# Two-layer network of attention, Fourier, expert and chunked RWKV stages

A Trainium2 kernel in Tile, and a series of changes to it. Each change is traced through the code, then its result is given.

The kernel runs a first block of attention mixers and a feed-forward part, then a Fourier layer with routed experts, then an RWKV stage with experts over 256 tokens. In the RWKV stage `rwkv_group` splits 256 tokens into four chunks of 64, forms products on TensorE in PSUM, inverts triangular chunk blocks in `rwkv_inverse`, and carries a state from chunk to chunk scaled by `pc`. ScalarE and VectorE evacuate and scale the results into SBUF tiles of the pool `gp`, and GpSimd multiplies some tiles there. Tile derives semaphores from the reads and writes of tiles, and tags with a fixed `bufs` count reuse a slot only after all accessors of the earlier tile are done.

## The kernel

This version passes the check below. Parts that the changes do not touch are left out, as marked.

~~~python
import math
from contextlib import ExitStack
import concourse.bass as bass
import concourse.tile as tile
from concourse import mybir
F32 = mybir.dt.float32
F32R = mybir.dt.float32r
BF16 = mybir.dt.bfloat16
U32 = mybir.dt.uint32
AF = mybir.ActivationFunctionType
OP = mybir.AluOpType
AX = mybir.AxisListType
PSUM = bass.MemoryType.PSUM
DRAM = bass.MemoryType.DRAM
T = 256
D = 1024
FF = 2816
EPS = 1e-6
NEG = -1e30
NB = {"g": 2, "uv": 3, "st": 4, "nal": 3, "bz": 1, "oh": 3, "rh": 3, "mh": 10, "pk": 4, "rr": 3, "c1": 0, "c2": 0, "c3": 0, "mk": 0, "mc": 0, "bt": 0, "fq": 2, "rt": 2, "ra": 3, "rb": 8, "fz": 1, "rc": 12, "fh": 1, "fl": 3, "aw": 2, "ff": 1, "fe": 0, "fx": 0, "fat": 0, "r1": 4, "h1": 4, "wu": 3, "nat": 3, "lb": 4, "lk": 1, "li": 2, "z": 2, "xi": 1, "bdm": 2, "ar": 2, "pf": 2, "pp": 3, "ou": 2, "lv": 1, "rows": 1, "tr": 1}
TRN = "pp"
PB = {"acc": 4, "mm": 3, "tr": 1, "at": 3, "py": 1}
NBZ, NW, NZ = 2, 1, 2
SCRATCH = {"x": (T, D), "ada": (2, 2, 6 * D), "rows": (12, 512), "rk": (8, 128, 5, T), "rv": (4, 128, D), "cc": (4, 128, 128)}
def make_constants(np):
    f32 = np.float32
    c = {}
    c["ident"] = np.eye(128, dtype=f32)
    c["flip"] = np.ascontiguousarray(np.eye(128, dtype=f32)[::-1])
    rows = np.repeat(np.arange(T // 64), 64).astype(f32)
    cols = np.tile(np.arange(64), T // 64).astype(f32)
    freqs = (f32(10000.0) ** (-np.arange(0, 32, 2, dtype=f32) / f32(32))).astype(f32)
    tabs = []
    for fn, sign in ((np.cos, 1.0), (np.sin, -1.0)):
        r, k = fn(rows[:, None] * freqs), fn(cols[:, None] * freqs)
        tabs.append(np.concatenate([sign * r, r, sign * k, k], axis=1))
    c["rope"] = np.stack(tabs, 1).astype(f32)
    rel = np.arange(512) - 255
    n = np.abs(rel)
    bucket = np.where(n < 8, n, 8 + sum((n >= b).astype(int) for b in (12, 16, 23, 32, 46, 64, 91)))
    bucket = bucket + np.where(rel > 0, 16, 0)
    c["bucket"] = (bucket[None, :] == np.arange(32)[:, None]).astype(f32)
    wm = np.zeros((12, 512), f32)
    wm[:8, n > 128] = NEG
    c["wmask"] = wm
    ang = 2.0 * np.pi * ((np.arange(T)[:, None] * np.arange(T)[None, :]) % T) / T
    c["dft"] = (np.concatenate([np.cos(ang[:, :129]), -np.sin(ang[:, 1:128]), np.cos(ang), np.sin(ang)], 1) / 16.0).astype(f32)
    r = np.arange(16)
    c["blk"] = np.repeat(np.eye(16, dtype=f32)[:, :, None], 32, 2)
    c["blk4"] = np.repeat((r[:, None] % 4 == np.arange(4)[None, :]).astype(f32)[:, :, None], 32, 2)
    c["grpsel"] = (r[:, None] // 4 == np.arange(4)[None, :]).astype(f32)
    p = np.arange(128)
    before = p[:, None] < p[None, :]
    same = p[:, None] // 64 == p[None, :] // 64
    tri, msk, m16 = [], [], []
    for b in (before, before.T):
        incl = b | (p[:, None] == p[None, :])
        tri.append((incl & same) * (-0.5 * math.exp(-0.5)))
        msk.append(np.tile(np.concatenate([b[:64, :64], incl[:64, :64]], 1), (2, 1)))
        m16.append(np.stack([(b & (p[:, None] // 16 != p[None, :] // 16))[i, i // 32 * 32:][:32] for i in p]))
    c["tri"] = np.stack(tri, 1).astype(f32)
    c["msk"] = np.stack(msk, 1).astype(f32)
    c["m16"] = np.stack(m16, 1).astype(f32)
    c["hsel"] = (p[:, None] % 32 // 16 == np.arange(2)[None, :]).astype(f32)
    c["id16"] = (p[:, None] % 16 == np.arange(16)[None, :]).astype(f32)
    c["eye2"] = (p[:, None] % 64 == np.arange(64)[None, :]).astype(f32)
    c["hsum"] = (p[:, None] // 64 == np.arange(32)[None, :]).astype(f32)
    c["hback"] = np.stack([(p[:, None] - 32 * b == p[None, :] // 64) for b in range(4)], 1).astype(f32)
    c["halfsel"] = (p[:, None] // 64 == np.arange(2)[None, :]).astype(f32)
    c["iota"] = np.tile(np.arange(T, dtype=f32), (128, 1))
    c["tok"] = (np.arange(128)[:, None] + 128 * np.arange(2)[None, :]).astype(f32)
    return c
class Net:
    def __init__(self, nc, tc, ins, out, scratch):
        self.nc, self.tc, self.i, self.out, self.scratch = nc, tc, ins, out, scratch
    def load(self, src, shape):
        ring = self.ring
        if isinstance(ring, list):
            (a, na), (b, nb) = ring
            self.turn += 1
            ring = a if self.turn * na % (na + nb) < na else b
        t = ring.tile([128] + shape, F32, name="raw")
        self.nc.sync.dma_start(t, src)
        return t
    def split(self, raw):
        out = []
        n = raw.shape[1]
        for c in range(0, n, n // 2):
            r = raw[:, c:c + n // 2]
            hi = self.hl.tile(list(r.shape), F32R, name="whi")
            lo = self.hl.tile(list(r.shape), F32R, name="wlo")
            self.nc.scalar.activation(hi, r, AF.Copy)
            self.nc.vector.tensor_sub(lo, r, hi.bitcast(F32))
            out += [(hi[:, k], lo[:, k]) for k in range(n // 2)]
        return out
    def mm3(self, out, lh, rh, start, stop):
        for j, (a, b) in enumerate(((0, 0), (1, 0), (0, 1))):
            self.nc.tensor.matmul(out, lh[a], rh[b], start=start and j == 0, stop=stop and j == 2)
    def mm(self, out, lhsT, rhs, start=True, stop=True):
        self.nc.tensor.matmul(out, lhsT, rhs, start=start, stop=stop)
    def tr(self, out, in_):
        n = in_.shape[0]
        self.nc.tensor.transpose(out, in_, self.ident[:n, :n])
    def rsqrt(self, out, in_, scale, eps):
        nc = self.nc
        nc.vector.tensor_scalar(out, in_, scale, eps, op0=OP.mult, op1=OP.add)
        nc.scalar.activation(out, out, AF.Sqrt)
        nc.vector.reciprocal(out, out)
    def rstat(self, x):
        rs = []
        for t in range(2):
            junk = self.small.tile([128, D], BF16, name="junk", bufs=1)
            ss = self.small.tile([128, 1], F32, name="ss")
            r = self.small.tile([128, 1], F32, name="rms")
            self.nc.scalar.activation(junk, x[t], AF.Square, accum_out=ss)
            self.rsqrt(r, ss, 1.0 / D, EPS)
            rs.append(r)
        return rs
    def feature_vec(self, src, name, n=8):
        t = self.small.tile([128, n], F32, name=name)
        self.nc.gpsimd.dma_start(t, src.rearrange("(k p) -> p k", p=128))
        return t
    def bcast(self, src, n, name):
        t = self.small.tile([128, n], F32, name=name)
        self.nc.gpsimd.dma_start(t, bass.AP(tensor=src.tensor, offset=src.offset, ap=[[0, 128], [1, n]]))
        return t
    def xT(self, x, g, tag="acc"):
        nc = self.nc
        hi = self.hp.tile([128, 8, T], F32R, name="hTh")
        lo = self.hp.tile([128, 8, T], F32R, name="hTl")
        for k2 in range(4):
            p = self.ps.tile([128, 2, T], F32, name=tag, bufs=PB[tag])
# ... lines 133 to 143 left out
    def halves_T(self, tiles, n, scale=None):
        nc = self.nc
        hi = self.act.tile([128, n, T], F32R, name="pTh", bufs=4 // n)
        lo = self.act.tile([128, n, T], F32R, name="pTl", bufs=4 // n)
        for t in range(2):
            p = self.ps.tile([128, n, 128], F32, name="tr", bufs=PB["tr"])
            for k in range(n):
                self.tr(p[:, k], tiles[t][:, k * 128:(k + 1) * 128])
            sl = slice(t * 128, (t + 1) * 128)
            nc.scalar.activation(hi[:, :, sl], p, AF.Copy)
            nc.vector.tensor_sub(lo[:, :, sl], p, hi[:, :, sl].bitcast(F32))
        return hi, lo
    def dense(self, hT, src, K, n0, n1, evac):
        for n in range(n0, n1):
            pt = [self.ps.tile([128, 512], F32, name="mm", bufs=PB["mm"]) for _ in range(2)]
# ... lines 159 to 170 left out
    def ffn(self, x, g, win, wout):
# ... lines 172 to 175 left out
        acc = [[self.ps.tile([128, 512], F32, name="acc", bufs=PB["acc"]) for _ in range(2)] for _ in range(2)]
        for f in range(11):
            pt = [self.ps.tile([128, 2, 256], F32, name="mm", bufs=PB["mm"]) for _ in range(2)]
            for kh in range(2):
                raw = self.ring.tile([128, 4, 2, 256], F32, name="raw")
# ... lines 181 to 191 left out
            for t in range(2):
                sl = self.act.tile([128, 256], F32, name="sl")
                h = self.act.tile([128, 256], F32, name="hd")
# ... lines 195 to 211 left out
    def bias_table(self):
        nc, i = self.nc, self.i
        tb = self.bias
        raw = self.ring.tile([128, 2048], F32, name="raw")
        oh, wm, rows, flip = raw[:32, :512], raw[:12, 512:1024], raw[:12, 1024:1536], raw[:, 1536:1664]
        tab = self.small.tile([32, 12], F32, name="tab")
# ... lines 218 to 221 left out
        p = self.ps.tile([12, 512], F32, name="mm", bufs=PB["mm"])
# ... lines 223 to 227 left out
        for h in range(0, 12, 4):
            rev = self.ring.tile([128, 4, 384], F32, name="raw")
# ... lines 230 to 232 left out
            for n in range(3):
                p = self.ps.tile([128, 512], F32, name="mm", bufs=PB["mm"])
                self.mm(p, flip, a[:, n * 512:(n + 1) * 512])
                nc.scalar.copy(b[:, h * 384 + n * 512:][:, :512], p)
    def attend(self, t, qT, js, half, kT, bias, sink, sums):
        nc = self.nc
        sl = slice(half * 64, (half + 1) * 64)
        p = self.ps.tile([128, 2, T], F32, name="at", bufs=PB["at"])
        for a, j in enumerate(js):
            self.mm(p[:, a], qT[sl, j, t * 128:(t + 1) * 128], kT[sl])
        e = self.act.tile([128, 2, T], F32, name="b2k", bufs=6)
        nm = self.small.tile([128, 2], F32, name="nm")
# ... lines 245 to 247 left out
        else:
            src = self.act.tile([128, 2, T], F32, name="b2k", bufs=6)
# ... lines 250 to 257 left out
    def probs_T(self, e):
        p = self.ps.tile([128, 2, 2, 128], F32, name="at", bufs=PB["at"])
        for i in range(2):
            for c in range(2):
                self.tr(p[:, i, c], e[:, i, c * 128:(c + 1) * 128])
        o = self.act.tile([128, 2, 2, 128], F32, name="b2k", bufs=6)
        self.copy(o, p)
        return o
    _flip = 0
    def copy(self, o, p):
        self._flip ^= 1
        if self._flip:
            self.nc.scalar.copy(o, p)
        else:
            self.nc.vector.tensor_copy(o, p)
    def mixer(self, x, l):
# ... lines 274 to 278 left out
        for t in range(2):
            r = self.small.tile([128, 1], F32, name="rmsh")
# ... lines 281 to 283 left out
        qkv = [[self.qp.tile([128, 512], F32, name="qkv", bufs=10) for _ in range(5)] for _ in range(2)]
        def put(t, n, p):
            nc.scalar.activation(qkv[t][n], p, AF.Copy, scale=rs[t])
# ... lines 287 to 289 left out
        for n in range(3):
            yn = y[n](l, qkv)
            gate = [self.qp.tile([128, 1024], F32, name="gate", bufs=4) for _ in range(2)]
            def put_gate(t, c, p):
                nc.scalar.activation(gate[t][:, (c - 5 - 2 * n) * 512:][:, :512], p, AF.Tanh, scale=rh[t])
            self.dense(hT, win, D, 5 + 2 * n, 7 + 2 * n, put_gate)
            yT = self.halves_T(yn, 4)
            def put_branch(t, c, p):
                gs = gate[t][:, c * 512:(c + 1) * 512]
                nc.vector.scalar_tensor_tensor(gs, gs, 1.0, p, op0=OP.add, op1=OP.mult)
                if n:
                    ms = merged[t][:, c * 512:(c + 1) * 512]
                    nc.gpsimd.tensor_add(ms, ms, gs)
# ... lines 303 to 306 left out
        def put_x(t, c, p):
            xs = x[t][:, c * 512:(c + 1) * 512]
            nc.vector.scalar_tensor_tensor(xs, p, 0.5, xs, op0=OP.mult, op1=OP.add)
        self.dense(mT, i["w_out"][l], D, 0, 2, put_x)
    def pair_T(self, views, name, n):
        o = self.qp.tile([128, n, T], F32, name=name)
        for t in range(2):
            p = self.ps.tile([128, n, 128], F32, name="at", bufs=PB["at"])
            for j in range(n):
                self.tr(p[:, j], views(t, j))
            self.copy(o[:, :, t * 128:(t + 1) * 128], p)
        return o
    def mixer_a(self, l, qkv):
# ... lines 320 to 323 left out
        for t in range(2):
            q, kv = qkv[t][0], qkv[t][1]
            tabs = {}
            for nm, gn, sc in (("q", qg, 0.125), ("k", kg, 1.0)):
                tb = self.small.tile([128, 2, 64], F32, name="rt" + nm)
# ... lines 329 to 335 left out
            o = self.act.tile([128, 640], F32, name="ro", bufs=1)
            po = self.act.tile([128, 640], F32, name="po")
            for nm, src, dst, h in (("q", q, o[:, :512], 8), ("k", kv[:, :128], o[:, 512:], 2)):
                sq = self.act.tile([128, 512], F32, name="b2k", bufs=6)
                v = lambda a: a.rearrange("p (h d) -> p h d", d=64)
                nc.gpsimd.tensor_mul(sq[:, :h * 64], src, src)
                r = self.small.tile([128, 8], F32, name="rq")
                nc.vector.tensor_reduce(r[:, :h], v(sq[:, :h * 64]), axis=AX.X, op=OP.add)
                self.rsqrt(r[:, :h], r[:, :h], 1.0 / 64, EPS)
                n = self.act.tile([128, 512], F32, name="b2k", bufs=6)
# ... lines 346 to 349 left out
                s2 = self.act.tile([128, 512], F32, name="b2k", bufs=6)
# ... lines 351 to 364 left out
    def attn_ab(self, qT, kT, v, bias, sink):
        nc = self.nc
        ys = []
        for t in range(2):
            sums = self.small.tile([128, 8], F32, name="sums")
            es = []
            if sink is not None:
                snk = self.small.tile([128, 8], F32, name="snk")
            py = self.ps.tile([128, 8, 64], F32, name="py", bufs=PB["py"])
# ... lines 374 to 392 left out
            y = self.act.tile([128, 512], F32, name="y", bufs=2)
# ... lines 394 to 396 left out
    def mixer_b(self, l, qkv):
# ... lines 398 to 400 left out
        for t in range(2):
            o = self.act.tile([128, 512], F32, name="b2k", bufs=6)
# ... lines 403 to 409 left out
    def mixer_c(self, l, qkv):
        nc, i = self.nc, self.i
        linit = 0.8 - 0.6 * math.exp(-0.3 * l)
        ex = self.small.tile([128, 2], F32, name="lex")
# ... lines 414 to 419 left out
        nlam = self.small.tile([128, 1], F32, name="nlam")
# ... lines 421 to 425 left out
        for t in range(2):
            o = self.act.tile([128, 512], F32, name="b2k", bufs=6)
# ... lines 428 to 432 left out
        for t in range(2):
            py = self.ps.tile([128, 4, 128], F32, name="py", bufs=PB["py"])
            for h2 in range(2):
                at = self.act.tile([128, 2, T], F32, name="b2k", bufs=6)
                b = [self.bias[:, 8 + 2 * h2 + a, 128 - 128 * t:][:, :T] for a in range(2)]
                sums = self.small.tile([128, 2, 2], F32, name="sumc")
# ... lines 439 to 451 left out
            y = self.act.tile([128, 512], F32, name="y", bufs=2)
            yv = y.rearrange("p (h d) -> p h d", d=128)
            sq = self.act.tile([128, 4, 128], F32, name="b2k", bufs=6)
            nc.scalar.activation(sq, py, AF.Square)
            r = self.small.tile([128, 4], F32, name="rc")
# ... lines 457 to 462 left out
    def first_block(self, x):
        nc, i = self.nc, self.i
        with ExitStack() as es:
            pool = lambda name, bufs, e=es, **k: e.enter_context(self.tc.tile_pool(name=name, bufs=bufs, reuse_waits="tile", **k))
# ... lines 467 to 475 left out
            self.bias = b1.tile([128, 12, 384], F32, name="bias")
            self.rope = []
            for t in range(2):
                r = b1.tile([128, 2, 64], F32, name=f"rope{t}")
# ... lines 480 to 494 left out
    def final_norm(self, x, g, dst=None):
        nc = self.nc
        rs = self.rstat(x)
        with self.tc.tile_pool(name="fn", bufs=1) as fp:
            gb = fp.tile([128, D], F32, name="gb")
            nc.gpsimd.dma_start(gb, bass.AP(tensor=g.tensor, offset=g.offset, ap=[[0, 128], [1, D]]))
            for t in range(2):
                nc.vector.scalar_tensor_tensor(x[t], x[t], rs[t], gb, op0=OP.mult, op1=OP.mult)
                if dst is not None:
                    nc.sync.dma_start(dst[t * 128:(t + 1) * 128], x[t])
    def ada_work(self, pool):
        nc, i = self.nc, self.i
        self.mods = {}
        cT = pool.tile([128, 8, 32], F32, name="cT")
# ... lines 509 to 511 left out
        for l in range(2):
            res = pool.tile([128, 12, 128], F32, name="ares")
# ... lines 514 to 518 left out
            for n in range(12):
                p = self.ps.tile([128, 512], F32, name="mm", bufs=PB["mm"])
                for kh in range(2):
                    raw = self.aring.tile([128, 4, 512], F32, name="araw")
# ... lines 523 to 543 left out
    def ada_row(self, l, m, r, pool, bufs=2):
        o = pool.tile([128, D], F32, name="gB", bufs=bufs)
        src = self.scratch["ada"][l, r, m * D:(m + 1) * D]
        self.nc.sync.dma_start(o, bass.AP(tensor=src.tensor, offset=src.offset, ap=[[0, 128], [1, D]]))
        return o
    def normed(self, x, pool, name="xn", bufs=2):
        rs = self.rstat(x)
        xn = [pool.tile([128, D], F32, name=name, bufs=bufs) for _ in range(2)]
        for t in range(2):
            self.nc.vector.tensor_scalar(xn[t], x[t], rs[t], None, op0=OP.mult)
        return xn
    def fourier_T(self, r, x, fa, dft):
# ... lines 556 to 558 left out
        hi = self.hp.tile([128, 8, T], F32R, name="hTh")
        lo = self.hp.tile([128, 8, T], F32R, name="hTl")
        for g in range(4):
            y = fa.tile([128, 2, T], F32, name="fy", bufs=2)
            p = self.ps.tile([128, 2, T], F32, name="fq", bufs=NB["fq"])
# ... lines 564 to 572 left out
            p = self.ps.tile([128, 2, T], F32, name="fq", bufs=NB["fq"])
# ... lines 574 to 577 left out
            z = fa.tile([128, 2, T], F32, name="fz", bufs=NB["fz"])
            nc.scalar.copy(z, p)
            v = fa.tile([128, 2, T], F32, name="fv", bufs=NB["fz"])
# ... lines 581 to 586 left out
    def fourier_out(self, hT, x, gB):
        nc = self.nc
        def put(t, n, p):
            cs = slice(n * 512, (n + 1) * 512)
            tmp = self.act.tile([128, 512], F32, name="tmp")
            nc.vector.tensor_mul(tmp, p, gB[:, cs])
            nc.vector.tensor_add(x[t][:, cs], x[t][:, cs], tmp)
        self.dense(hT, self.i["fnet_wo_2"][0], D, 0, 2, put)
    def route_tables(self, pool):
        w = {}
        for nm, shape in (("blk", [16, 512]), ("blk4", [16, 128]), ("grpsel", [16, 4]), ("tok", [128, 2]), ("iota", [128, T])):
            w[nm] = pool.tile(shape, F32, name=nm)
# ... lines 599 to 602 left out
        ones = pool.tile([16, 128], F32, name="ones16")
        self.nc.vector.memset(ones, 1.0)
        w["ones"] = pool.tile([16, 128], F32R, name="ones16r")
        self.nc.vector.tensor_copy(w["ones"], ones)
        return w
    def router(self, pool, l, r, name, tmp):
        nc = self.nc
        s, a = self.mods[l, 1, r]
        rt = pool.tile([128, 8, 16], F32, name="rt" + name)
        nc.scalar.dma_start(rt, self.i["moe_router_2"][l].rearrange("(k p) e -> p k e", p=128))
        sb = tmp.tile([128, 8, 128], F32, name="sb", bufs=1)
        nc.gpsimd.tensor_copy(sb, s[:, :, None].to_broadcast([128, 8, 128]))
        p = self.ps.tile([128, 16], F32, name="tr", bufs=PB["tr"])
        for k in range(8):
            self.mm(p, sb[:, k], rt[:, k], k == 0, k == 7)
        c = pool.tile([128, 16], F32, name="rc" + name)
# ... lines 619 to 621 left out
    def route(self, l, r, x, tp, tb, router, xs, gt):
# ... lines 623 to 625 left out
        xT = [tp.tile([128, 4, T], F32, name="b4", bufs=2) for _ in range(2)]
        for k2 in range(4):
            p = self.ps.tile([128, 2, T], F32, name="rt", bufs=NB["rt"])
# ... lines 629 to 634 left out
        p = self.ps.tile([128, 2, 16], F32, name="tr", bufs=PB["tr"])
# ... lines 636 to 638 left out
        av = tp.tile([128, 2, 16], F32, name="aff")
        nm = self.small.tile([128, 2], F32, name="rnm")
# ... lines 641 to 649 left out
        at = tp.tile([16, T], F32, name="affT")
        p = self.ps.tile([16, T], F32, name="tr", bufs=PB["tr"])
# ... lines 652 to 654 left out
        vals = tp.tile([16, 32], F32, name="vals")
        idx = tp.tile([16, 32], U32, name="idx")
# ... lines 657 to 662 left out
        idf = tp.tile([16, 32], F32, name="idf")
        nc.vector.tensor_copy(idf, idx)
        bd = tp.tile([16, 512], F32R, name="bd")
        ohp = self.ps.tile([128, 512], F32, name="rt", bufs=NB["rt"])
# ... lines 667 to 672 left out
        for t in range(2):
            h = tp.tile([128, D], F32R, name="b4", bufs=2)
            lo = tp.tile([128, D], F32R, name="xnl", bufs=2)
# ... lines 676 to 678 left out
        oh = [tp.tile([128, 512], F32R, name="oh", bufs=2) for _ in range(2)]
        for e in range(0, 16, 8):
# ... lines 681 to 683 left out
            for k2 in range(4):
                p = self.ps.tile([128, 2, T], F32, name="rt", bufs=NB["rt"])
# ... lines 686 to 696 left out
        g4 = tp.tile([16, 2, 128], F32, name="g4")
        p = self.ps.tile([128, 2, 4], F32, name="tr", bufs=PB["tr"])
# ... lines 699 to 703 left out
    def first_layer(self, parts):
        nc, i, far = self.nc, self.i, self.far
        xs2 = (self.x, self.ctx)
        with ExitStack() as es, ExitStack() as right:
            pool = lambda name, bufs, e=es, **k: e.enter_context(self.tc.tile_pool(name=name, bufs=bufs, reuse_waits="tile", **k))
# ... lines 709 to 713 left out
            if "m0" in parts:
                xs = mp.tile([128, 8, 16, 64], F32, name="xs")
                gt = [mp.tile([128, 2, 4], F32, name=f"gt{r}") for r in range(2)]
                tb = self.route_tables(mp)
            with ExitStack() as e2:
                tp = pool("tp", 1, e2)
                if "f" in parts:
                    with ExitStack() as er:
                        fb = pool("fb", 1, er, side="right")
                        bo = fb.tile([128, D], F32, name="bo")
# ... lines 724 to 727 left out
                        with ExitStack() as ea:
                            fa = pool("fa", 1, ea)
                            dft = fa.tile([128, 2, 768], F32, name="dft")
                            nc.scalar.dma_start(dft, i["c_dft"].rearrange("(c p) n -> p c n", p=128))
                            gB, hT = {}, {}
                            def transform(r):
                                gB[r] = self.ada_row(0, 2, r, fb)
                                hT[r] = self.fourier_T(r, xs2[r], fa, dft)
                            def add_bias(r):
                                for t in range(2):
                                    tmp = fb.tile([128, D], F32, name="bog", bufs=1)
                                    nc.gpsimd.tensor_mul(tmp, bo, gB[r])
                                    nc.gpsimd.tensor_add(xs2[r][t], xs2[r][t], tmp)
# ... lines 741 to 757 left out
    def experts(self, l, streams, xs, gt, iota, mp):
        nc, i = self.nc, self.i
        ns = len(streams)
        M = 32 * ns
# ... lines 762 to 766 left out
        for e in range(16):
            ps = []
            for m in (wg, wu):
                p = self.ps.tile([128, 512], F32, name="mm", bufs=PB["mm"])[:, :w]
# ... lines 771 to 777 left out
            h = mp.tile([128, 512], F32, name="hid", bufs=2)[:, :w]
            nc.scalar.activation(h, ps[0], AF.Silu)
            nc.vector.tensor_mul(h, h, ps[1])
            p = self.ps.tile([128, 4, 128], F32, name="tr", bufs=PB["tr"])
            for q in range(nq):
                self.tr(p[:, q], h[:, q * 128:(q + 1) * 128])
            hT = mp.tile([128, 4, 128], F32, name="hidT", bufs=2)
            nc.vector.tensor_copy(hT[:, :nq], p[:, :nq])
            py = self.ps.tile([128, 512], F32, name="mm", bufs=PB["mm"])[:, :w]
# ... lines 787 to 795 left out
            if s0 == 0:
                stg = [mp.tile([128, D], F32, name=f"stg{r}", bufs=2) for r in range(ns)]
# ... lines 798 to 804 left out
            for r, x in enumerate(streams):
                ot = mp.tile([128, T], F32, name="ot", bufs=2)
                nc.vector.tensor_scalar(ot, iota, gt[r][:, 0, n:n + 1], gt[r][:, 1, n:n + 1],
                                        op0=OP.is_equal, op1=OP.mult)
                for t in range(2):
                    for hh in range(2):
                        cs = slice(hh * 512, (hh + 1) * 512)
                        p = self.ps.tile([128, 512], F32, name="rt", bufs=NB["rt"])
                        self.mm(p, ot[:, t * 128:(t + 1) * 128], stg[r][:, cs])
                        nc.vector.tensor_add(x[t][:, cs], x[t][:, cs], p)
    def bank(self, pool, srcs, name, tag="tr"):
        nc = self.nc
        rows = pool.tile([128, 128], F32, name="brows", bufs=1)
# ... lines 818 to 823 left out
        p = self.ps.tile([128, 512], F32, name=tag, bufs=PB[tag])
        self.tr(p[:, :n0], rows[:n0])
        t = pool.tile([128, n0], F32, name=name)
        nc.vector.tensor_copy(t, p[:, :n0])
        return [t[:, z] for z in out]
    def cp(self, eng, out, in_):
        if eng == 0:
            self.nc.gpsimd.tensor_scalar(out, in_, 1.0, None, op0=OP.mult)
        elif eng == 1:
            self.nc.vector.tensor_copy(out, in_)
        else:
            self.nc.scalar.copy(out, in_)
    def pmul(self, out, a, b):
        self.nc.gpsimd.tensor_mul(out, a, b)
    def rwkv(self, es, experts):
        nc, i = self.nc, self.i
        pool = lambda name, bufs, **k: es.enter_context(self.tc.tile_pool(name=name, bufs=bufs, reuse_waits="tile", **k))
# ... lines 841 to 843 left out
        for nm, shape in (("eye2", [128, 64]), ("halfsel", [128, 2])):
            w[nm] = rp.tile(shape, F32, name=nm)
# ... lines 846 to 849 left out
        w["a0h"] = rp.tile([128, 16], F32, name="a0h")
        nc.vector.tensor_scalar(w["a0h"], w["a0"], 0.5, None, op0=OP.mult)
        w["ka2"] = rp.tile([128, 8], F32, name="ka2")
        nc.vector.tensor_scalar(w["ka2"], w["ka"], -1.0, 2.0, op0=OP.mult, op1=OP.add)
        w["rkh"] = rp.tile([128, 8, 2], F32, name="rkh")
        for q in range(2):
            nc.vector.tensor_scalar(w["rkh"][:, :, q], w["rk"], 0.5, w["halfsel"][:, q:q + 1], op0=OP.mult, op1=OP.mult)
        w["nln2"] = rp.tile([128, 1], F32, name="nln2")
        nc.vector.memset(w["nln2"], -math.log(2.0))
        w["bonus"] = rp.tile([128, 2, 16], F32, name="bonus")
        self.put_rows(self.scratch["x"], self.x)
        with ExitStack() as es1:
            jp = es1.enter_context(self.tc.tile_pool(name="jp", bufs=1, reuse_waits="tile"))
            self.hl = es1.enter_context(self.tc.tile_pool(name="hl", bufs=NB["rh"], reuse_waits="tile"))
            self.ring = es1.enter_context(self.tc.tile_pool(name="ring", bufs=NB["rr"], reuse_waits="tile"))
            for nm, shape in (("hsum", [128, 32]), ("hback", [128, 4, 128])):
                w[nm] = jp.tile(shape, F32, name=nm)
# ... lines 867 to 873 left out
        y = yp.tile([128, 2, D], F32, name="y")
        with ExitStack() as es2:
            self.ps = es2.enter_context(self.tc.tile_pool(name="psg", bufs=1, space=PSUM, reuse_waits="tile"))
            gp = es2.enter_context(self.tc.tile_pool(name="gp", bufs=1, reuse_waits="tile"))
            for nm, shape in (("tri", [128, 2, 128]), ("msk", [128, 2, 128]), ("m16", [128, 2, 32]), ("hsel", [128, 2]),
                              ("id16", [128, 16])):
                w[nm] = gp.tile(shape, F32, name=nm)
                nc.gpsimd.dma_start(w[nm], i["c_" + nm])
            w["ee"] = [[gp.tile([128, 4, 65], F32, name=f"ee{d}{n}") for n in range(2)] for d in range(2)]
            w["z"] = [[gp.tile([128, 8, 128], F32, name=f"z{d}{n}") for n in range(NZ)] for d in range(2)]
# ... lines 884 to 888 left out
            for nm in ("w2", "a2"):
                w[nm] = [gp.tile([128, 2, 256], F32, name=f"{nm}{n}") for n in range(NW)]
            w["btz"] = [gp.tile([128, 2, 2 * T], F32, name=f"btz{n}") for n in range(NBZ)]
# ... lines 892 to 895 left out
            for hpp in range(4):
# ... lines 897 to 903 left out
                g["w0"] = gp.tile([128, 2, 256], F32, name="w0", bufs=2)
                src = i["rw_w0_2"][0]
                q.dma_start(g["w0"], bass.AP(tensor=src.tensor, offset=src.offset + f0, ap=[[0, 128], [D, 2], [1, 256]]))
                for r, j0, j1 in ((1, 3, 5), (0, 0, 3)):
                    g["op", r] = gp.tile([128, 2, j1 - j0, 256], F32, name=f"op{r}", bufs=1)
                    q.dma_start(g["op", r], self.scratch["rk"][2 * hpp:2 * hpp + 2, :, j0:j1].rearrange("h p j t -> p h j t"))
                g["v"] = yp.tile([128, 2, 256], F32, name="vt", bufs=2)
# ... lines 911 to 920 left out
        self.x = [xp.tile([128, D], F32, name=f"x{t}") for t in range(2)]
# ... lines 922 to 925 left out
        with ExitStack() as es3:
            pool3 = lambda name, bufs: es3.enter_context(self.tc.tile_pool(name=name, bufs=bufs, reuse_waits="tile"))
# ... lines 928 to 931 left out
    def rwkv_project(self, rp, jp, xs):
        nc, i, w = self.nc, self.i, self.rw
        hT = jp.tile([128, 8, 2, T], F32, name="hT")
        xx = jp.tile([128, 8, 2, T], F32, name="xx")
        for r, x in enumerate(xs):
            s, a = self.mods[1, 0, r]
            xn = self.normed(x, jp)
            for k2 in range(4):
                p = self.ps.tile([128, 2, T], F32, name="acc", bufs=PB["acc"])
                for kk in range(2):
# ... lines 942 to 946 left out
                    else:
                        nc.vector.tensor_scalar(hT[:, k, r], p[:, kk], a[:, k:k + 1], s[:, k:k + 1], op0=OP.mult, op1=OP.add)
            def diff(c0, c1, step, line):
                n = abs(step)
                for c in range(c0, c1):
                    h = hT[:, c, r].rearrange("p (l t) -> p l t", t=line)
                    d = xx[:, c, r].rearrange("p (l t) -> p l t", t=line)
                    cut = slice(n, line) if step < 0 else slice(0, line - n)
                    far = slice(0, line - n) if step < 0 else slice(n, line)
                    end = slice(0, n) if step < 0 else slice(line - n, line)
                    (nc.gpsimd if c % 2 else nc.vector).tensor_sub(d[:, :, cut], h[:, :, far], h[:, :, cut])
                    nc.vector.tensor_scalar(d[:, :, end], h[:, :, end], -1.0, None, op0=OP.mult)
# ... lines 959 to 966 left out
        def mix(j, k, ns):
            o = jp.tile([128, 2 * T], F32, name="mk", bufs=3)[:, :ns * T]
            nc.vector.scalar_tensor_tensor(o, xx[:, k, :ns].rearrange("p r t -> p (r t)"), w["mix"][:, 8 * j + k:8 * j + k + 1],
                                           hT[:, k, :ns].rearrange("p r t -> p (r t)"), op0=OP.mult, op1=OP.add)
            return o
        def halves(j, ns):
            out = []
            for k in range(8):
                hi = jp.tile([128, 2 * T], F32R, name="mh", bufs=NB["mh"])[:, :ns * T]
                lo = jp.tile([128, 2 * T], F32R, name="ml", bufs=NB["mh"])[:, :ns * T]
                m = mix(j, k, ns)
                nc.scalar.activation(hi, m, AF.Copy)
                nc.vector.tensor_sub(lo, m, hi.bitcast(F32))
                out.append((hi, lo))
            return out
        def lora(nm, j, ns):
            lw = jp.tile([128, 8, 128], F32, name="lora", bufs=2)
# ... lines 984 to 988 left out
            p = self.ps.tile([128, 512], F32, name="mm", bufs=PB["mm"])[:, :ns * T]
            for k in range(8):
                self.mm(p, lw[:, k], mix(j, k, ns), k == 0, k == 7)
            t = rp.tile([128, ns, T], F32, name="l" + nm)
# ... lines 993 to 999 left out
        def project_T(j, src, ns, put):
            m = halves(j, ns)
            for n in range(2):
                ps = [self.ps.tile([128, 512], F32, name="acc", bufs=PB["acc"])[:, :ns * T] for _ in range(4)]
# ... lines 1004 to 1013 left out
        def put_r(n, ps):
            for b, p in enumerate(ps):
                t = jp.tile([128, T], F32, name="pr", bufs=2)
                self.copy(t, p)
                nc.sync.dma_start(rk[4 * n + b, :, 1], t)
        def put_k(n, ps):
            ts = []
            sums = self.ps.tile([128, 512], F32, name="mm", bufs=PB["mm"])
            for b, p in enumerate(ps):
                hp = 4 * n + b
                t = jp.tile([128, 2, 2, T], F32, name="pk", bufs=NB["pk"])
# ... lines 1025 to 1027 left out
                sq = jp.tile([128, 2 * T], F32, name="sq", bufs=2)
# ... lines 1029 to 1031 left out
            inv = jp.tile([128, 2 * T], F32, name="sq", bufs=2)
# ... lines 1033 to 1035 left out
            for b, t in enumerate(ts):
                hp = 4 * n + b
                q = self.ps.tile([128, 2, T], F32, name="mm", bufs=PB["mm"])
# ... lines 1039 to 1042 left out
        def project_v():
            m = halves(3, 2)
            for n in range(2):
                ps = [self.ps.tile([128, 512], F32, name="acc", bufs=PB["acc"]) for _ in range(4)]
# ... lines 1047 to 1054 left out
                for rt in range(4):
                    t = jp.tile([128, 512], F32, name="pv", bufs=2)
# ... lines 1057 to 1064 left out
    def rwkv_group(self, gp, hpp, d, r, g, y, st, turn):
# ... lines 1066 to 1077 left out
        uv = gp.tile([128, 2, 2, 2, 128], F32, name="uv", bufs=NB["uv"])
# ... lines 1079 to 1082 left out
        p = self.ps.tile([128, 2, 256], F32, name="pf", bufs=NB["pf"])
        for t in range(2):
            self.mm(p[:, t], w["lw"][:, r, t * 128:(t + 1) * 128], g["w2"][:, d])
        sg = gp.tile([128, 2, 256], F32, name="sg2", bufs=2)
        nc.vector.tensor_add(sg, p, g["w0"][:, d, None].to_broadcast([128, 2, 256]))
        nc.scalar.activation(sg, sg, AF.Tanh, scale=0.5)
        nc.vector.tensor_scalar(sg, sg, 1.0, None, op0=OP.add)
        ar = gp.tile([128, 2, 2, na, 128], F32, name=f"ar{r}", bufs=NB["ar"] if r == 0 else 2)
        bkn = gp.tile([128, 2, 2, 2, 128], F32, name="bkn", bufs=NB["nat"])
        aln = gp.tile([128, 2, 2, 2, 128], F32, name="aln", bufs=NB["nal"])
        pc = gp.tile([128, 2, 4], F32, name="pc", bufs=3)
        G = gp.tile([128, 16, na * 64], F32, name=f"tri{r}", bufs=NB["g"])
        for hp in range(2):
            k = hpp * 2 + hp
            p = self.ps.tile([128, 2, 128], F32, name="pf", bufs=NB["pf"])
            for t in range(2):
                self.mm(p[:, t], sg[:, t, hp * 128:(hp + 1) * 128], w["tri"][:, d])
            pa = self.ps.tile([128, T], F32, name="pf", bufs=NB["pf"])
# ... lines 1101 to 1103 left out
            e3 = gp.tile([128, 4, 64], F32, name="e3", bufs=2)
# ... lines 1105 to 1107 left out
            th = gp.tile([128, T], F32, name="th", bufs=2)
            nc.scalar.activation(th, pa, AF.Tanh, scale=0.5, bias=w["a0h"][:, d * 8 + k:d * 8 + k + 1])
            keep = r == 0 and d == 0
            bk = gp.tile([128, 4, 2, 64], F32, name="bk0" if keep else "bk", bufs=2)
# ... lines 1112 to 1126 left out
            bt = gp.tile([128, 4, 2, 64], F32, name="bt", bufs=2)
            nc.vector.tensor_mul(bt, bk, e3[:, :, None].to_broadcast([128, 4, 2, 64]))
            btf = bt.rearrange("p c s t -> p (c s t)")
            for t in range(2):
                p = self.ps.tile([128, 3, 128], F32, name=TRN, bufs=NB[TRN])
# ... lines 1132 to 1137 left out
                nc.scalar.copy(aln[:, hp, t, 0], p[:, 2])
            btz = w["btz"][(turn + hp) % NBZ]
            nc.scalar.copy(btz[:64, 0], btf[:64])
            self.cp(NB["bz"], btz[64:, 1], btf[64:])
            if r == 0:
                for q in range(2):
                    n = hp * 2 + q
                    p = self.ps.tile([128, 4, 2, 64], F32, name="pp", bufs=NB["pp"])
# ... lines 1146 to 1149 left out
            else:
                p = self.ps.tile([128, 8, 64], F32, name="pp", bufs=NB["pp"])
# ... lines 1152 to 1155 left out
        p = self.ps.tile([128, 2, 4, 64], F32, name="pp", bufs=NB["pp"])
        for c in range(4):
            t, a = divmod(c, 2)
            for n, (hp, q, qs) in enumerate(heads):
                far = own[1 - a]
                self.mm(p[own[a], t, n], G[far, 4 * n + c, :64], uv[far, hp, t, a, qs])
        self.copy(aln[:, :, :, 1].rearrange("p h t c -> p t h c"), p.rearrange("p t (h q) v -> p t h (q v)", h=2))
        if r == 0 and d == 1:
            for hp in range(2):
# ... lines 1165 to 1167 left out
                p = self.ps.tile([128, 2, 2], F32, name="pp", bufs=NB["pp"])
# ... lines 1169 to 1171 left out
        Z = self.rwkv_inverse(gp, d, G, turn // 2)
        W = {}
        for t in (0, 1) if d == 0 else (1, 0):
            p = self.ps.tile([128, 2, 2, 2, 64], F32, name="ou", bufs=NB["ou"])
# ... lines 1176 to 1178 left out
            W[t] = gp.tile([128, 2, 128], F32, name="wu", bufs=NB["wu"])
# ... lines 1180 to 1182 left out
        p = self.ps.tile([128, 4, 2, 64], F32, name="ou", bufs=NB["ou"])
        for c in sorted(chain):
            t, a = divmod(c, 2)
            for hp, q, qs in heads:
                self.mm(p[qs, c, hp], bkn[:, hp, t, a, qs], uv[:, hp, t, a, qs])
        C = gp.tile([128, 4, 2, 64], F32, name="cs", bufs=2)
        nc.vector.tensor_mul(C[:, c0:c1], p[:, c0:c1], pc.rearrange("p h c -> p c h")[:, c0:c1, :, None].to_broadcast([128, c1 - c0, 2, 64]))
        M = gp.tile([128, 2, 2, 2, 64], F32, name="mt", bufs=2)
        for a in range(2):
            ts = [t for t in range(2) if 2 * t + a in later]
            p = self.ps.tile([128, 2, 2, 64], F32, name="ou", bufs=NB["ou"])
            for t in ts:
# ... lines 1195 to 1198 left out
        S = {}
        for c in order:
            S[c] = st
            if c not in chain:
                continue
            if c not in later:
                st = C[:, c]
                continue
            p = self.ps.tile([128, 2, 64], F32, name="ou", bufs=NB["ou"])
            for hp, q, qs in heads:
                self.mm(p[qs, hp], M[qs, c % 2, c // 2, hp], st[qs, hp])
            s2 = gp.tile([128, 2, 64], F32, name="st", bufs=NB["st"])
            for hp in range(2):
                nc.vector.scalar_tensor_tensor(s2[:, hp], p[:, hp], pc[:, hp, c:c + 1], C[:, c, hp], op0=OP.mult, op1=OP.add)
            st = s2
        if r == 1:
            return st
        gt = gp.tile([128, 2, 2, 128], F32, name="gt", bufs=1)
        for a in range(2):
            p = self.ps.tile([128, 2, 2, 64], F32, name="ou", bufs=NB["ou"])
# ... lines 1219 to 1222 left out
        yp = [self.ps.tile([128, 2, 2, 64], F32, name="ou", bufs=NB["ou"]) for q in range(2)]
# ... lines 1224 to 1234 left out
    def rwkv_inverse(self, gp, d, G, turn):
        nc, w = self.nc, self.rw
        b32 = [slice(b * 32, (b + 1) * 32) for b in range(4)]
        G = G.rearrange("p (u a) c -> p u a c", a=2)
        part = lambda n, m: G[b32[n], :, n // 2, m % 2 * 32:m % 2 * 32 + 32]
        lb = gp.tile([128, 8, 32], F32, name="lb32", bufs=1)
# ... lines 1241 to 1245 left out
        m16 = gp.tile([128, 8, 32], F32, name="m32", bufs=2)
        self.pmul(m16, lb, w["m16"][:, d, None].to_broadcast([128, 8, 32]))
        cc = gp.tile([128, 8, 16], F32, name="cc", bufs=2)
        nc.vector.tensor_scalar(cc, lb[:, :, :16], w["hsel"][:, 0:1], None, op0=OP.mult)
        nc.vector.scalar_tensor_tensor(cc, lb[:, :, 16:], w["hsel"][:, 1:2], cc, op0=OP.mult, op1=OP.add)
        zc = gp.tile([128, 8, 16], F32, name="zc", bufs=2)
# ... lines 1252 to 1254 left out
        rows = gp.tile([128, 16, 8, 16], F32, name="rows", bufs=NB["rows"])
        nc.sync.dma_start(rows, bass.AP(tensor=dr.tensor, offset=dr.offset, ap=[[2048, 8], [0, 16], [1, 2048]]))
        for n in range(15):
            j = n if d == 0 else 15 - n
            ts = slice(j + 1, 16) if d == 0 else slice(0, j)
            tm = gp.tile([128, 8, 16], F32, name="tm", bufs=2)
            nc.vector.tensor_mul(tm[:, :, :15 - n], rows[:, j, :, ts], zc[:, :, j:j + 1].to_broadcast([128, 8, 15 - n]))
            nc.vector.tensor_sub(zc[:, :, ts], zc[:, :, ts], tm[:, :, :15 - n])
        zb = gp.tile([128, 8, 32], F32, name="zb", bufs=2)
        xb = gp.tile([128, 8, 32], F32, name="xb", bufs=2)
# ... lines 1265 to 1267 left out
        e = gp.tile([128, 8, 32], F32, name="e16", bufs=1)
        p = self.ps.tile([128, 8, 32], F32, name="lv", bufs=NB["lv"])
        for u in range(8):
            for b in b32:
                self.mm(p[b, u], m16[b, u], xb[b, u])
        nc.scalar.copy(e, p)
        pairs = [(2 * n + d, 2 * n + 1 - d) for n in range(2)]
        p = self.ps.tile([128, 8, 32], F32, name="lv", bufs=NB["lv"])
        for u in range(8):
            for b in b32:
                self.mm(p[b, u], e[b, u], zb[b, u])
        nc.vector.tensor_sub(zb, zb, p)
        xb = gp.tile([128, 8, 32], F32, name="xb", bufs=2)
        nc.vector.transpose(xb.rearrange("p u t -> p (u t)"), zb.rearrange("p u t -> p (u t)"))
        z = w["z"][d][turn % NZ]
        for n, b in enumerate(b32):
            if n % 2:
                nc.scalar.copy(z[b, :, b], zb[b])
            else:
                self.cp(NB["c2"], z[b, :, b], zb[b])
        ev = gp.tile([128, 8, 32], F32, name="e32", bufs=1)
        pe = self.ps.tile([128, 8, 32], F32, name="lv", bufs=NB["lv"])
        for u in range(8):
            for f, h in pairs:
                self.mm(pe[b32[h], u], part(f, h)[:, u], xb[b32[f], u])
        for f, h in pairs:
            self.copy(ev[b32[h]], pe[b32[h]])
        pz = self.ps.tile([128, 8, 32], F32, name="lv", bufs=NB["lv"])
# ... lines 1296 to 1301 left out
    def rwkv_norm(self, gp, hpp, g, y):
# ... lines 1303 to 1306 left out
        rows = gp.tile([128, 2, 256], F32, name="lnx", bufs=1)
# ... lines 1308 to 1310 left out
        g2 = gp.tile([128, 256], F32, name="g2", bufs=1)
        nc.sync.dma_start(g2, i["rw_g2_2"][0, :, fs])
        p = self.ps.tile([128, 2, 256], F32, name="pp", bufs=NB["pp"])
        for t in range(2):
            self.mm(p[:, t], w["lg"][:, 0, t * 128:(t + 1) * 128], g2)
        A = gp.tile([128, 2, 256], F32, name="oA", bufs=1)
        B = gp.tile([128, 2, 256], F32, name="oB", bufs=1)
# ... lines 1318 to 1322 left out
        mu = self.small.tile([128, 2, 4], F32, name="mu")
        va = self.small.tile([128, 2, 4], F32, name="va")
# ... lines 1325 to 1327 left out
        sq = gp.tile([128, 2, 256], F32, name="osq", bufs=1)
# ... lines 1329 to 1334 left out
    def rwkv_out(self, gB, x, y):
        yT = self.xT([y[:, t] for t in range(2)], None)
        def put(t, n, p):
            cs = slice(n * 512, (n + 1) * 512)
            tmp = self.act.tile([128, 512], F32, name="tmp")
            self.nc.vector.tensor_mul(tmp, p, gB[:, cs])
            self.nc.vector.tensor_add(x[t][:, cs], x[t][:, cs], tmp)
        self.dense(yT, self.i["rw_wo_2"][0], D, 0, 2, put)
    def second_block(self, parts):
        if "f" in parts or "m0" in parts:
            self.first_layer(parts)
        with ExitStack() as es:
            pool = lambda name, bufs, **k: es.enter_context(self.tc.tile_pool(name=name, bufs=bufs, reuse_waits="tile", **k))
# ... lines 1348 to 1350 left out
            if "m1" in parts:
# ... lines 1352 to 1356 left out
                xs = mp.tile([128, 8, 16, 32], F32, name="xs")
                gt = [mp.tile([128, 2, 4], F32, name="gt0")]
                tb = self.route_tables(mp)
                with self.tc.tile_pool(name="tp", bufs=1, reuse_waits="tile") as tp:
# ... lines 1361 to 1366 left out
    def open_ps(self):
        self.psx = ExitStack()
        self.ps = self.psx.enter_context(self.tc.tile_pool(name="ps", bufs=1, space=PSUM, reuse_waits="tile"))
    def fill(self, n):
        for _ in range(n):
            if self.filler is not None and next(self.filler, None) is None:
                self.filler = None
    def rows(self, name, src):
        pool = self.far.enter_context(self.tc.tile_pool(name=name, bufs=1, side="right", reuse_waits="tile"))
        v = [pool.tile([128, D], F32, name=f"{name}{t}") for t in range(2)]
        for t in range(2):
            self.nc.sync.dma_start(v[t], src[t * 128:(t + 1) * 128])
        return v
    def put_rows(self, dst, v):
        for t in range(2):
            self.nc.sync.dma_start(dst[t * 128:(t + 1) * 128], v[t])
    def build(self, parts=("1", "f", "m0", "r", "m1", "n")):
        nc, i = self.nc, self.i
        self.far = ExitStack()
        with ExitStack() as es:
            cst = es.enter_context(self.tc.tile_pool(name="cst", bufs=1))
            self.ad = es.enter_context(self.tc.tile_pool(name="ad", bufs=1))
            self.ident = cst.tile([128, 128], F32, name="ident")
# ... lines 1390 to 1392 left out
            self.filler = self.ada_work(adw.enter_context(self.tc.tile_pool(name="adw", bufs=1, side="right")))
            if "1" in parts:
                with self.tc.tile_pool(name="small", bufs=2) as self.small:
                    self.first_block(self.x)
                    self.final_norm(self.x, i["norm_final"])
            with self.tc.tile_pool(name="aring", bufs=4) as self.aring:
# ... lines 1399 to 1407 left out
def kernel(**inputs):
# ... lines 1409 to 1415 left out
    for name, a in given.items():
        arrays[f"in_{name}_dram"] = a
        aps[name] = nc.dram_tensor(f"in_{name}_dram", a.shape, mybir.dt.from_np(a.dtype), kind="ExternalInput").ap()
    out = nc.dram_tensor("out_0_dram", (1, T, D), F32, kind="ExternalOutput").ap()
    scratch = {n: nc.dram_tensor(n + "_scratch", s, F32).ap() for n, s in SCRATCH.items()}
# ... lines 1421 to 1425 left out
~~~

## The check

Each version is built for the chip and then run in the instruction-level simulator with its race detector on. The run must end, and the outputs must be finite and agree with the reference within bounds. A version can fail by a data race (a PSUM bank conflict among them), a semaphore race, a deadlock, NaN or inf, wrong values, a read of memory that it has not written, or a refusal by the build. The simulator fills memory that was never written with NaN and refuses most reads of bytes that still belong to an earlier tile. Tile gives a tile its slot at its first write; tiles of one tag take their slots in the order in which the code first writes them, while other ready work may be reordered; a deadlock over slots is found when the kernel is built.

## Change 1, to the kernel above

This one passes the check and is taken as given; a later change starts from it.

~~~diff
--- before.py
+++ after.py
@@ -17,7 +17,7 @@
 FF = 2816
 EPS = 1e-6
 NEG = -1e30
-NB = {"g": 2, "uv": 3, "st": 4, "nal": 3, "bz": 1, "oh": 3, "rh": 3, "mh": 10, "pk": 4, "rr": 3, "c1": 0, "c2": 0, "c3": 0, "mk": 0, "mc": 0, "bt": 0, "fq": 2, "rt": 2, "ra": 3, "rb": 8, "fz": 1, "rc": 12, "fh": 1, "fl": 3, "aw": 2, "ff": 1, "fe": 0, "fx": 0, "fat": 0, "r1": 4, "h1": 4, "wu": 3, "nat": 3, "lb": 4, "lk": 1, "li": 2, "z": 2, "xi": 1, "bdm": 2, "ar": 2, "pf": 2, "pp": 3, "ou": 2, "lv": 1, "rows": 1, "tr": 1}
+NB = {"g": 2, "uv": 3, "st": 4, "nal": 3, "bz": 1, "kt": 0, "p1": 0, "oh": 3, "rh": 3, "mh": 10, "pk": 4, "rr": 3, "c1": 0, "c2": 0, "c3": 0, "mk": 0, "mc": 0, "bt": 0, "fq": 2, "rt": 2, "ra": 3, "rb": 8, "fz": 1, "rc": 12, "fh": 1, "fl": 3, "aw": 2, "ff": 1, "fe": 0, "fx": 0, "fat": 0, "r1": 4, "h1": 4, "wu": 3, "nat": 3, "lb": 4, "lk": 1, "li": 2, "z": 2, "xi": 1, "bdm": 2, "ar": 2, "pf": 2, "pp": 3, "ou": 2, "lv": 1, "rows": 1, "tr": 1}
 TRN = "pp"
 PB = {"acc": 4, "mm": 3, "tr": 1, "at": 3, "py": 1}
 NBZ, NW, NZ = 2, 1, 2
@@ -1086,7 +1086,7 @@
         sg = gp.tile([128, 2, 256], F32, name="sg2", bufs=2)
         nc.vector.tensor_add(sg, p, g["w0"][:, d, None].to_broadcast([128, 2, 256]))
         nc.scalar.activation(sg, sg, AF.Tanh, scale=0.5)
-        nc.vector.tensor_scalar(sg, sg, 1.0, None, op0=OP.add)
+        (nc.vector, nc.gpsimd)[NB["p1"]].tensor_scalar(sg, sg, 1.0, None, op0=OP.add)
         ar = gp.tile([128, 2, 2, na, 128], F32, name=f"ar{r}", bufs=NB["ar"] if r == 0 else 2)
         bkn = gp.tile([128, 2, 2, 2, 128], F32, name="bkn", bufs=NB["nat"])
         aln = gp.tile([128, 2, 2, 2, 128], F32, name="aln", bufs=NB["nal"])
@@ -1159,7 +1159,7 @@
             for n, (hp, q, qs) in enumerate(heads):
                 far = own[1 - a]
                 self.mm(p[own[a], t, n], G[far, 4 * n + c, :64], uv[far, hp, t, a, qs])
-        self.copy(aln[:, :, :, 1].rearrange("p h t c -> p t h c"), p.rearrange("p t (h q) v -> p t h (q v)", h=2))
+        nc.scalar.copy(aln[:, :, :, 1].rearrange("p h t c -> p t h c"), p.rearrange("p t (h q) v -> p t h (q v)", h=2))
         if r == 0 and d == 1:
             for hp in range(2):
                 k = hpp * 2 + hp
@@ -1186,7 +1186,7 @@
             for hp, q, qs in heads:
                 self.mm(p[qs, c, hp], bkn[:, hp, t, a, qs], uv[:, hp, t, a, qs])
         C = gp.tile([128, 4, 2, 64], F32, name="cs", bufs=2)
-        nc.vector.tensor_mul(C[:, c0:c1], p[:, c0:c1], pc.rearrange("p h c -> p c h")[:, c0:c1, :, None].to_broadcast([128, c1 - c0, 2, 64]))
+        nc.scalar.copy(C[:, c0:c1], p[:, c0:c1])
         M = gp.tile([128, 2, 2, 2, 64], F32, name="mt", bufs=2)
         for a in range(2):
             ts = [t for t in range(2) if 2 * t + a in later]
@@ -1201,16 +1201,14 @@
             S[c] = st
             if c not in chain:
                 continue
-            if c not in later:
-                st = C[:, c]
-                continue
-            p = self.ps.tile([128, 2, 64], F32, name="ou", bufs=NB["ou"])
-            for hp, q, qs in heads:
-                self.mm(p[qs, hp], M[qs, c % 2, c // 2, hp], st[qs, hp])
-            s2 = gp.tile([128, 2, 64], F32, name="st", bufs=NB["st"])
-            for hp in range(2):
-                nc.vector.scalar_tensor_tensor(s2[:, hp], p[:, hp], pc[:, hp, c:c + 1], C[:, c, hp], op0=OP.mult, op1=OP.add)
-            st = s2
+            z = C[:, c]
+            if c in later:
+                p = self.ps.tile([128, 2, 64], F32, name="ou", bufs=NB["ou"])
+                for hp, q, qs in heads:
+                    self.mm(p[qs, hp], M[qs, c % 2, c // 2, hp], st[qs, hp])
+                nc.vector.tensor_add(z, z, p)
+            st = gp.tile([128, 2, 64], F32, name="st", bufs=NB["st"])
+            nc.vector.tensor_mul(st, z, pc[:, :, c:c + 1].to_broadcast([128, 2, 64]))
         if r == 1:
             return st
         gt = gp.tile([128, 2, 2, 128], F32, name="gt", bufs=1)
@@ -1291,7 +1289,7 @@
             for f, h in pairs:
                 self.mm(pe[b32[h], u], part(f, h)[:, u], xb[b32[f], u])
         for f, h in pairs:
-            self.copy(ev[b32[h]], pe[b32[h]])
+            nc.scalar.copy(ev[b32[h]], pe[b32[h]])
         pz = self.ps.tile([128, 8, 32], F32, name="lv", bufs=NB["lv"])
         for u in range(8):
             for f, h in pairs:
~~~

## Change 2, to the kernel above

~~~diff
--- before.py
+++ after.py
@@ -17,7 +17,7 @@
 FF = 2816
 EPS = 1e-6
 NEG = -1e30
-NB = {"g": 2, "uv": 3, "st": 4, "nal": 3, "bz": 1, "oh": 3, "rh": 3, "mh": 10, "pk": 4, "rr": 3, "c1": 0, "c2": 0, "c3": 0, "mk": 0, "mc": 0, "bt": 0, "fq": 2, "rt": 2, "ra": 3, "rb": 8, "fz": 1, "rc": 12, "fh": 1, "fl": 3, "aw": 2, "ff": 1, "fe": 0, "fx": 0, "fat": 0, "r1": 4, "h1": 4, "wu": 3, "nat": 3, "lb": 4, "lk": 1, "li": 2, "z": 2, "xi": 1, "bdm": 2, "ar": 2, "pf": 2, "pp": 3, "ou": 2, "lv": 1, "rows": 1, "tr": 1}
+NB = {"g": 2, "uv": 3, "st": 4, "nal": 3, "oh": 3, "rh": 3, "mh": 10, "pk": 4, "rr": 3, "c1": 0, "c2": 0, "c3": 0, "mk": 0, "mc": 0, "bt": 0, "fq": 2, "rt": 2, "ra": 3, "rb": 8, "fz": 1, "rc": 12, "fh": 1, "fl": 3, "aw": 2, "ff": 1, "fe": 0, "fx": 0, "fat": 0, "r1": 4, "h1": 4, "wu": 3, "nat": 3, "lb": 4, "lk": 1, "li": 2, "z": 2, "xi": 1, "bdm": 2, "ar": 2, "pf": 2, "pp": 3, "ou": 2, "lv": 1, "rows": 1, "tr": 1}
 TRN = "pp"
 PB = {"acc": 4, "mm": 3, "tr": 1, "at": 3, "py": 1}
 NBZ, NW, NZ = 2, 1, 2
@@ -1138,7 +1138,7 @@
                 nc.scalar.copy(aln[:, hp, t, 0], p[:, 2])
             btz = w["btz"][(turn + hp) % NBZ]
             nc.scalar.copy(btz[:64, 0], btf[:64])
-            self.cp(NB["bz"], btz[64:, 1], btf[64:])
+            nc.vector.tensor_copy(btz[64:, 1], btf[64:])
             if r == 0:
                 for q in range(2):
                     n = hp * 2 + q
@@ -1272,13 +1272,16 @@
                 self.mm(p[b, u], m16[b, u], xb[b, u])
         nc.scalar.copy(e, p)
         pairs = [(2 * n + d, 2 * n + 1 - d) for n in range(2)]
-        p = self.ps.tile([128, 8, 32], F32, name="lv", bufs=NB["lv"])
+        pxz = self.ps.tile([128, 2, 8, 32], F32, name="lv", bufs=NB["lv"])
+        px, pz = pxz[:, 0], pxz[:, 1]
         for u in range(8):
             for b in b32:
-                self.mm(p[b, u], e[b, u], zb[b, u])
-        nc.vector.tensor_sub(zb, zb, p)
-        xb = gp.tile([128, 8, 32], F32, name="xb", bufs=2)
-        nc.vector.transpose(xb.rearrange("p u t -> p (u t)"), zb.rearrange("p u t -> p (u t)"))
+                self.mm(px[b, u], zb[b, u], e[b, u])
+        for u in range(8):
+            for b in b32:
+                self.mm(pz[b, u], e[b, u], zb[b, u])
+        nc.vector.tensor_sub(xb, xb, px)
+        nc.vector.tensor_sub(zb, zb, pz)
         z = w["z"][d][turn % NZ]
         for n, b in enumerate(b32):
             if n % 2:
~~~

The change computes both the `zb` update and its transpose by matmul into one PSUM tile `pxz`, updates `xb` in place, and names VectorE directly for the `btz` copy. Two things are to be checked: whether `zb` transposed times `e` is what must be subtracted for `xb` to stay the blockwise transpose of `zb`, and whether the halves `px` and `pz` keep separate results within one bank.

A matmul computes `lhsT.T @ rhs`. Per 32-row block, `e` is m16ᵀ·xb, so the old product eᵀ·zb is xbᵀ·m16·zb; it is the correction zb·m16·zb of a block inverse when `xb` enters as zbᵀ. The old code then transposed zb − eᵀ·zb, which gives zbᵀ − zbᵀ·e. The new `self.mm(px[b, u], zb[b, u], e[b, u])` yields zbᵀ·e, and `nc.vector.tensor_sub(xb, xb, px)` subtracts it. Both matmul sets read `zb` before `nc.vector.tensor_sub(zb, zb, pz)` overwrites it, an order Tile keeps. `xb` remains the transpose.

`pxz` holds 2·8·32 = 512 fp32 per partition, exactly one 2 KiB bank; `px` takes columns 0 to 255 and `pz` 256 to 511. Every matmul is a complete group with `start` and `stop` true. By the Trainium skill's page "PSUM — Partial Sum Buffer", a starting matmul clears written-bits over the bank and its quadrants, never data. No later matmul accumulates here, so both halves survive.

The `btz` copy was `self.cp` with 1, which calls the same `tensor_copy`.

Verdict: it passes the check.

Result: the version passed the check.

## Change 3, on top of change 1

This one passes the check and is taken as given; later changes start from it.

~~~diff
--- before.py
+++ after.py
@@ -17,10 +17,10 @@
 FF = 2816
 EPS = 1e-6
 NEG = -1e30
-NB = {"g": 2, "uv": 3, "st": 4, "nal": 3, "bz": 1, "kt": 0, "p1": 0, "oh": 3, "rh": 3, "mh": 10, "pk": 4, "rr": 3, "c1": 0, "c2": 0, "c3": 0, "mk": 0, "mc": 0, "bt": 0, "fq": 2, "rt": 2, "ra": 3, "rb": 8, "fz": 1, "rc": 12, "fh": 1, "fl": 3, "aw": 2, "ff": 1, "fe": 0, "fx": 0, "fat": 0, "r1": 4, "h1": 4, "wu": 3, "nat": 3, "lb": 4, "lk": 1, "li": 2, "z": 2, "xi": 1, "bdm": 2, "ar": 2, "pf": 2, "pp": 3, "ou": 2, "lv": 1, "rows": 1, "tr": 1}
+NB = {"g": 2, "uv": 3, "st": 4, "nal": 3, "bz": 1, "cm": 2, "nz": 2, "kt": 0, "p1": 0, "c1x": 0, "oh": 3, "rh": 3, "mh": 10, "pk": 4, "rr": 3, "c1": 2, "c2": 0, "c3": 0, "mk": 0, "mc": 0, "bt": 0, "fq": 2, "rt": 2, "ra": 3, "rb": 8, "fz": 1, "rc": 12, "fh": 1, "fl": 3, "aw": 2, "ff": 1, "fe": 0, "fx": 0, "fat": 0, "r1": 4, "h1": 4, "wu": 3, "nat": 3, "lb": 4, "lk": 1, "li": 2, "z": 2, "xi": 1, "bdm": 2, "ar": 2, "pf": 2, "pp": 3, "ou": 2, "lv": 1, "rows": 1, "tr": 1}
 TRN = "pp"
 PB = {"acc": 4, "mm": 3, "tr": 1, "at": 3, "py": 1}
-NBZ, NW, NZ = 2, 1, 2
+NBZ, NW = 2, 1
 SCRATCH = {"x": (T, D), "ada": (2, 2, 6 * D), "rows": (12, 512), "rk": (8, 128, 5, T), "rv": (4, 128, D), "cc": (4, 128, 128)}
 def make_constants(np):
     f32 = np.float32
@@ -880,7 +880,7 @@
                 w[nm] = gp.tile(shape, F32, name=nm)
                 nc.gpsimd.dma_start(w[nm], i["c_" + nm])
             w["ee"] = [[gp.tile([128, 4, 65], F32, name=f"ee{d}{n}") for n in range(2)] for d in range(2)]
-            w["z"] = [[gp.tile([128, 8, 128], F32, name=f"z{d}{n}") for n in range(NZ)] for d in range(2)]
+            w["z"] = [[gp.tile([128, 8, 128], F32, name=f"z{d}{n}") for n in range(NB["nz"])] for d in range(2)]
             for d in range(2):
                 for e in w["ee"][d]:
                     nc.vector.memset(e[:, :, d * 64:d * 64 + 1], 1.0)
@@ -1125,7 +1125,12 @@
                 nc.vector.tensor_mul(ar[:, hp, :, n].rearrange("p t (a c) -> p t a c", a=2),
                                      ee.rearrange("p (t a) c -> p t a c", a=2)[..., e0:e0 + 64], tok(op[:, hp, n]))
             bt = gp.tile([128, 4, 2, 64], F32, name="bt", bufs=2)
-            nc.vector.tensor_mul(bt, bk, e3[:, :, None].to_broadcast([128, 4, 2, 64]))
+            if NB["kt"]:
+                bt4, e4 = bt.rearrange("p (t a) s c -> p t (a s) c", a=2), e3.rearrange("p (t a) c -> p t a c", a=2)
+                nc.vector.tensor_mul(bt4[:, :, 0:4:3], bk4[:, :, 0:4:3], e4)
+                self.pmul(bt4[:, :, 1:3], bk4[:, :, 1:3], e4)
+            else:
+                nc.vector.tensor_mul(bt, bk, e3[:, :, None].to_broadcast([128, 4, 2, 64]))
             btf = bt.rearrange("p c s t -> p (c s t)")
             for t in range(2):
                 p = self.ps.tile([128, 3, 128], F32, name=TRN, bufs=NB[TRN])
@@ -1185,9 +1190,9 @@
             t, a = divmod(c, 2)
             for hp, q, qs in heads:
                 self.mm(p[qs, c, hp], bkn[:, hp, t, a, qs], uv[:, hp, t, a, qs])
-        C = gp.tile([128, 4, 2, 64], F32, name="cs", bufs=2)
+        C = gp.tile([128, 4, 2, 64], F32, name="cs", bufs=NB["cm"])
         nc.scalar.copy(C[:, c0:c1], p[:, c0:c1])
-        M = gp.tile([128, 2, 2, 2, 64], F32, name="mt", bufs=2)
+        M = gp.tile([128, 2, 2, 2, 64], F32, name="mt", bufs=NB["cm"])
         for a in range(2):
             ts = [t for t in range(2) if 2 * t + a in later]
             p = self.ps.tile([128, 2, 2, 64], F32, name="ou", bufs=NB["ou"])
@@ -1277,7 +1282,7 @@
         nc.vector.tensor_sub(zb, zb, p)
         xb = gp.tile([128, 8, 32], F32, name="xb", bufs=2)
         nc.vector.transpose(xb.rearrange("p u t -> p (u t)"), zb.rearrange("p u t -> p (u t)"))
-        z = w["z"][d][turn % NZ]
+        z = w["z"][d][turn % NB["nz"]]
         for n, b in enumerate(b32):
             if n % 2:
                 nc.scalar.copy(z[b, :, b], zb[b])
~~~

## Change 4, on top of change 3

~~~diff
--- before.py
+++ after.py
@@ -1206,14 +1206,16 @@
             S[c] = st
             if c not in chain:
                 continue
-            z = C[:, c]
-            if c in later:
-                p = self.ps.tile([128, 2, 64], F32, name="ou", bufs=NB["ou"])
-                for hp, q, qs in heads:
-                    self.mm(p[qs, hp], M[qs, c % 2, c // 2, hp], st[qs, hp])
-                nc.vector.tensor_add(z, z, p)
-            st = gp.tile([128, 2, 64], F32, name="st", bufs=NB["st"])
-            nc.vector.tensor_mul(st, z, pc[:, :, c:c + 1].to_broadcast([128, 2, 64]))
+            if c not in later:
+                st = C[:, c]
+                continue
+            p = self.ps.tile([128, 2, 64], F32, name="ou", bufs=NB["ou"])
+            for hp, q, qs in heads:
+                self.mm(p[qs, hp], M[qs, c % 2, c // 2, hp], st[qs, hp])
+            s2 = gp.tile([128, 2, 64], F32, name="st", bufs=NB["st"])
+            for hp in range(2):
+                nc.vector.scalar_tensor_tensor(s2[:, hp], p[:, hp], pc[:, hp, c:c + 1], C[:, c, hp], op0=OP.mult, op1=OP.add)
+            st = s2
         if r == 1:
             return st
         gt = gp.tile([128, 2, 2, 128], F32, name="gt", bufs=1)
~~~

The change has the state loop take `C[:, c]` directly as the first state and form later ones as `p` times `pc` plus `C`, leaving the evacuation of `C` as it was. Two things are to be checked: whether the `C` that this loop reads already carries the factor `pc`, and whether the `cs` slot behind a state taken from `C` stays held until that state's last read.

In the version it starts from, `C` is filled by `nc.scalar.copy(C[:, c0:c1], p[:, c0:c1])`, a copy with no scale, and the diff does not touch that line. The only factor came from the `tensor_mul` into `st`, which the diff removes. The new loop sets `st = C[:, c]` for a chunk outside `later`, so that state is the raw chunk product with no `pc` at all.

For a chunk in `later`, `scalar_tensor_tensor` with `op0=OP.mult, op1=OP.add` gives `p` times `pc` plus `C[:, c, hp]`. The propagated product is scaled and the chunk's own product is not, while the recurrence needs `pc` on their sum. Such a state enters `S` on the next trip and, for a chunk in `later`, feeds that trip's matmul with `M`; the last one leaves through `return st` for `r == 1`, so the missing factor is carried on to following chunks.

The `cs` tag has `NB["cm"]` 2 slots. A read through a view such as `C[:, c]` is an access to its tile, and Tile frees the slot only after every accessor, so the bytes stay intact until their last read. Storage holds; the values lack their decay.

Verdict: it gives wrong values.

Result: the version gave wrong values.

~~~text
output 0 (1, 256, 1024): relative error 7.382e-01 (under 2e-2 is asked for); farthest at (0, 59, 570): 3.201808214187622 for -7.177482604980469
~~~

## Change 5, on top of change 3

~~~diff
--- before.py
+++ after.py
@@ -1294,7 +1294,7 @@
             for f, h in pairs:
                 self.mm(pe[b32[h], u], part(f, h)[:, u], xb[b32[f], u])
         for f, h in pairs:
-            nc.scalar.copy(ev[b32[h]], pe[b32[h]])
+            self.copy(ev[b32[h]], pe[b32[h]])
         pz = self.ps.tile([128, 8, 32], F32, name="lv", bufs=NB["lv"])
         for u in range(8):
             for f, h in pairs:
~~~

The change evacuates the two blocks of `pe` into `ev` through `self.copy`, which alternates between ScalarE and VectorE, instead of always on ScalarE. Two things are to be checked: whether accesses by the two engines to the one bank of `pe` are kept from colliding, and whether both blocks of `ev` are complete before the `pz` matmuls read them.

`pairs` is `[(2 * n + d, 2 * n + 1 - d) for n in range(2)]`, so `h` is 1 and 3 for `d` 0, and 0 and 2 for `d` 1. `b32[h]` is a block of 32 partitions, one whole quadrant. `pe` is `[128, 8, 32]` in F32, 1 KiB per partition and so within one bank. The two copies read that bank in different quadrants, which the Trainium skill's page "PSUM — Partial Sum Buffer" reports as clean for two engines. The `pe` matmuls come earlier as writers of the tile, and Tile puts both copies behind them. No two engines meet in one quadrant of the bank.

Each copy writes its own 32 partitions of `ev`, with all 8·32 columns. `pz` matmuls reading `ev` depend on the writer of the bytes they take, and Tile emits a wait for each writing engine whose write the reader has not yet observed, so a read of the ScalarE block and a read of the VectorE block are each covered.

Two trips flip `_flip` twice. One copy lands on each engine, and the parity seen by following `self.copy` calls is unchanged. Both engines copy fp32 from PSUM to SBUF without scaling.

Verdict: it passes the check.

Result: the version passed the check.
